# Two hybrid attention, state-space and feed-forward transformer blocks

A Trainium2 kernel in raw Bass, and a series of changes to it. Each change is traced through the code, then its result is given.

The kernel runs layers of attention, state-space mixing and feed-forward on 256 tokens of width 1024, with tokens held as two 128-row tiles. Weights stream by DMA into three `RAW` buffers; ScalarE copies each piece into one of five `HI` buffers and VectorE writes the remainder into `LO`, while activations are transposed into matching halves `xt.H` and `xt.L`. TensorE accumulates the products of these halves in PSUM, whose eight banks `mmb` and `aux` hand out four each. Every engine has one semaphore: `go` queues an instruction that increments it and returns a token of semaphore and count, and `need` queues a wait unless that count has already been met. Buffers go back to their pools together with the tokens that their next user must wait for.

## The inputs

The reference program's inputs, by name, type and shape:

~~~text
x: float32 [1, 256, 1024]
ffn1_norm: float32 [2, 1024]
ffn1_w_gate: float32 [2, 1024, 2816]
ffn1_w_up: float32 [2, 1024, 2816]
ffn1_w_down: float32 [2, 2816, 1024]
mix_norm: float32 [2, 1024]
w_in: float32 [2, 1024, 6944]
q_norm: float32 [2, 256]
w_uq: float32 [2, 256, 576]
kv_norm: float32 [2, 128]
w_ukv: float32 [2, 128, 768]
w_br_mla: float32 [2, 384, 1024]
w_br_moba: float32 [2, 384, 1024]
w_br_dil: float32 [2, 256, 1024]
w_out: float32 [2, 1024, 1024]
ffn2_norm: float32 [2, 1024]
ffn2_w_gate: float32 [2, 1024, 2816]
ffn2_w_up: float32 [2, 1024, 2816]
ffn2_w_down: float32 [2, 2816, 1024]
final_norm: float32 [1024]
ffn1_w_in_2: float32 [2, 1024, 5632]
ffn1_w_out_2: float32 [2, 2816, 1024]
ln1_g_2: float32 [2, 1024]
ln1_b_2: float32 [2, 1024]
w_mix_in_2: float32 [2, 1024, 11792]
gate_bias_2: float32 [2, 3, 1024]
diff_lambda_2: float32 [2, 4, 64]
diff_subln_g_2: float32 [2, 128]
ssm_conv_w_2: float32 [2, 4, 1536]
ssm_conv_b_2: float32 [2, 1536]
ssm_dt_bias_2: float32 [2, 16]
ssm_A_log_2: float32 [2, 16]
ssm_D_2: float32 [2, 16]
ssm_norm_g_2: float32 [2, 1024]
w_branch_2: float32 [2, 3, 1024, 1024]
w_mix_out_2: float32 [2, 1024, 1024]
ln2_g_2: float32 [2, 1024]
ln2_b_2: float32 [2, 1024]
ffn2_w_in_2: float32 [2, 1024, 5632]
ffn2_w_out_2: float32 [2, 2816, 1024]
ln3_g_2: float32 [2, 1024]
ln3_b_2: float32 [2, 1024]
~~~

## The kernel

This version passes the check below. Parts that the changes do not touch are left out, as marked.

~~~python
import math
from collections import deque
from contextlib import ExitStack
import numpy as np
import concourse.bass as bass
from concourse import mybir
F32 = mybir.dt.float32
F32R = mybir.dt.float32r
ACT = mybir.ActivationFunctionType
ALU = mybir.AluOpType
AX_X = mybir.AxisListType.X
D = 1024
DFF = 2816
NCH = DFF // 256
NEG = -1e30
PIECE = 1024
BLOCK = 2048
NRAW = 3
NHL = 5
N_IN1 = 6944
MIX2 = 11792
QA, KA, VA, ZB, XBC, DTB, QC, KC, VC, GP = (0, 1024, 2048, 3072, 4096, 5632, 5648, 6672, 7696, 8720)
ALPHA = 4.0 ** 0.25
def plan():
    pieces = []
    def gemm(key, idx, nk, ranges):
        width = sum(c1 - c0 for _, c0, c1 in ranges)
        per = PIECE // width
        for k in range(0, nk, per):
            pieces.append((key, width, [(idx, kt, ranges) for kt in range(k, min(nk, k + per))]))
    def ffn(key, l, gate, up, shift, down):
        for c in range(NCH):
            gemm((key, "up", l, c), (l,), 8,
                 [(gate, 256 * c, 256 * c + 256), (up, shift + 256 * c, shift + 256 * c + 256)])
        gemm((key, "down", l), (l,), 22, [(down, 0, 1024)])
# ... lines 36 to 77 left out
_Q = [("w_in", 416 + 128 * i) for i in range(6)] + [("w_in", 1568 + 128 * i) for i in range(12)]
QK1 = [[(n, c, c + 128) for n, c in _Q[4 * i:4 * i + 4]] for i in range(5)]
COLS = {}
ROWS = {"lam": (0, 256), "dtb": (256, 272), "alog": (272, 288), "dsk": (288, 304)}
def cols_plan():
    out, at = [], 0
    for l in (0, 1):
        for name, n in (("ffn1_norm", 8), ("mix_norm", 8), ("q_norm", 2), ("kv_norm", 1), ("ffn2_norm", 8),
                        ("diff_subln_g_2", 1), ("ssm_norm_g_2", 8), ("ssm_conv_w_2", 48), ("ssm_conv_b_2", 12)):
            out.append((name, l, at, n))
            COLS[(name, l)] = at
            at += n
    return out, at
_COLS, NCOLS = cols_plan()
VROWS = ["final"] + [(l, n) for l in (0, 1) for n in
                     ("ln1_g", "ln1_b", "gb0", "gb1", "gb2", "ln2_g", "ln2_b", "ln3_g", "ln3_b")]
def place_pieces():
    blocks, cur, used = [], [], 0
    for i, (key, width, kts) in enumerate(plan()):
        n = width * len(kts)
        if used + n > BLOCK:
            blocks.append((cur, used))
            cur, used = [], 0
        cur.append((i, used, n))
        used += n
    blocks.append((cur, used))
    return blocks
class Engine:
    def __init__(self, sem):
        self.sem, self.queue, self.n, self.met = sem, [], 0, {}
    def need(self, *tokens):
        for t in tokens:
            if t is None:
                continue
            if isinstance(t, (list, deque)):
                self.need(*t)
                continue
            sem, v = t
            if self.met.get(id(sem), 0) < v:
                self.met[id(sem)] = v
                self.queue.append(lambda e, sem=sem, v=v: e.wait_ge(sem, v))
    def go(self, fn):
        self.n += 1
        self.queue.append(lambda e, fn=fn: fn(e).then_inc(self.sem, 1))
        return (self.sem, self.n)
    def put(self, fn):
        self.queue.append(fn)
    def run(self, e):
        for fn in self.queue:
            fn(e)
class Pool:
    def __init__(self, bufs):
        self.free = deque((b, []) for b in bufs)
    def get(self):
        return self.free.popleft()
    def put(self, buf, tokens):
        self.free.append((buf, list(tokens)))
class Line:
    def __init__(self, sem, buf):
        self.sem, self.buf, self.n, self.free = sem, buf, 0, []
def bass_two_blocks(nc: bass.Bass, x, wpack, cols, rows, vrows, ident_d, bias_d, msk_d, rope_d, scratch, out):
    ctx = ExitStack()
    with ctx:
        counter = [0]
        def sbuf(shape, dt=F32, scope=ctx):
            counter[0] += 1
            return scope.enter_context(nc.sbuf_tensor(f"t{counter[0]}", shape, dt))
        def sem(name):
            return ctx.enter_context(nc.semaphore(name))
        pe, act, dve, pool = (Engine(sem(n)) for n in ("s_pe", "s_act", "s_dve", "s_pool"))
        sp = Engine(sem("s_sp"))
        psum = [ctx.enter_context(nc.psum_tensor(f"ps{i}", [128, 512], F32)) for i in range(8)]
        mmb, aux = Pool(psum[0:4]), Pool(psum[4:8])
        RAW = [sbuf([128, BLOCK]) for _ in range(NRAW)]
        HI = [sbuf([128, PIECE], F32R) for _ in range(NHL)]
        LO = [sbuf([128, PIECE], F32R) for _ in range(NHL)]
        X = [sbuf([128, D]) for _ in range(2)]
        XNB = sbuf([128, 2, D])
        XN = [XNB[:, t, :] for t in (0, 1)]
        ident = sbuf([128, 128])
        colt = sbuf([128, NCOLS])
        STAT = sbuf([128, 512])
        stat_at = [0]
        def stat(n):
            if stat_at[0] + n > 512:
                stat_at[0] = 0
            a = STAT[:, stat_at[0]:stat_at[0] + n]
            stat_at[0] += n
            return a
        class XT:
            def __init__(self, nk, scope=ctx):
                self.H = sbuf([128, nk, 256], F32R, scope)
                self.L = sbuf([128, nk, 256], F32R, scope)
                self.tok = [None] * nk
                self.free = []
        xT = XT(8)
        phalf = sbuf([128, 2])
        t_half = pool.go(lambda e: e.memset(phalf[:, :], -0.5))
        def A(out, in_, func, need=(), scale=1.0, bias=None, accum=None):
            act.need(*need)
            kw = {}
            if bias is not None:
                kw["bias"] = bias
            if accum is not None:
                kw["accum_out"] = accum
            return act.go(lambda e: e.activation(out, in_, func, scale=scale, **kw))
        def TT(out, a, b, op, need=(), eng=None):
            g = eng or dve
            g.need(*need)
            return g.go(lambda e: e.tensor_tensor(out, a, b, op))
        def TS(out, a, s1, s2, op0, op1=None, need=()):
            dve.need(*need)
            if op1 is None:
                return dve.go(lambda e: e.tensor_scalar(out, a, s1, None, op0))
            return dve.go(lambda e: e.tensor_scalar(out, a, s1, s2, op0, op1))
        def STT(out, a, s, b, op0, op1, need=()):
            dve.need(*need)
            return dve.go(lambda e: e.scalar_tensor_tensor(out=out, in0=a, scalar=s, in1=b, op0=op0, op1=op1))
        def RED(out, a, op, need=(), negate=None):
            dve.need(*need)
            return dve.go(lambda e: e.tensor_reduce(out, a, AX_X, op, negate=negate))
        def RCP(out, a, need=()):
            dve.need(*need)
            return dve.go(lambda e: e.reciprocal(out, a))
        def CP(out, a, need=()):
            dve.need(*need)
            return dve.go(lambda e: e.tensor_copy(out, a))
        def mm(out, l, r, start, stop, last=False, skip=False):
            fn = lambda e: e.matmul(out, l, r, start=start, stop=stop, skip_group_check=skip)
            return pe.go(fn) if last else pe.put(fn)
        def tr(out, in_, last=False):
            k = in_.shape[0]
            fn = lambda e: e.transpose(out, in_, ident[0:k, 0:k])
            return pe.go(fn) if last else pe.put(fn)
        def rsqrt(var, need):
            n = var.shape[-1]
            r = stat(n)
            pool.need(t_half, *need)
            return r, pool.go(lambda e: e.tensor_tensor(r, var, phalf[:, 0:n], ALU.pow))
        def bc(ap, n):
            return ap.unsqueeze(2).broadcast_to([ap.shape[0], ap.shape[1], n])
        def bc1(ap, n):
            return ap.unsqueeze(1).broadcast_to([ap.shape[0], n, ap.shape[1]])
        def once(out, in_, name):
            s = sem(name)
            sp.put(lambda e: e.dma_start(out, in_).then_inc(s, 16))
            return (s, 16)
        def load(line, out, in_, need=()):
            sp.need(*line.free, *need)
            line.free = []
            line.n += 1
            sp.put(lambda e: e.dma_start(out, in_).then_inc(line.sem, 16))
            return (line.sem, 16 * line.n)
# ... lines 231 to 240 left out
        class Stream:
# ... lines 242 to 248 left out
            def load(self):
# ... lines 250 to 252 left out
                if b >= NRAW:
                    last = blocks[b - NRAW][0][-1][0]
                    if last not in self.t_lo:
                        return
                    sp.need(self.t_hi[last], self.t_lo[last])
                used = blocks[b][1]
                src = wpack[offs[b]:offs[b] + 128 * used].rearrange("(p c) -> p c", p=128)
                dst = RAW[b % NRAW][:, 0:used]
                sp.put(lambda e: e.dma_start(dst, src).then_inc(dsem[b % NRAW], 16))
                self.t_raw[b] = (dsem[b % NRAW], 16 * (b // NRAW + 1))
                self.loaded += 1
            def halve(self, i):
                b, off, n = where[i]
                raw = RAW[b % NRAW][:, off:off + n]
                hi, lo = HI[i % NHL][:, 0:n], LO[i % NHL][:, 0:n]
                self.t_hi[i] = A(hi, raw, ACT.Copy, [self.t_raw[b], self.t_pe.get(i - NHL)])
                self.t_lo[i] = TT(lo, raw, hi.bitcast(F32), ALU.subtract,
                                  [self.t_raw[b], self.t_hi[i], self.t_pe.get(i - NHL)])
            def ahead(self):
                while self.loaded < len(blocks) and (self.loaded < NRAW or
                                                     blocks[self.loaded - NRAW][0][-1][0] in self.t_lo):
                    self.load()
            def take(self, key):
                assert pieces[self.u][0] == key, (pieces[self.u][0], key)
                self.ahead()
                while self.split < min(len(pieces), self.u + NHL - 1):
                    self.halve(self.split)
                    self.split += 1
                    self.ahead()
                i = self.u
                _, width, kts = pieces[i]
                return HI[i % NHL], LO[i % NHL], width, [kt for _, kt, _ in kts], [self.t_hi[i], self.t_lo[i]]
            def done(self, tok):
                self.t_pe[self.u] = tok
                self.u += 1
                bg_step()
        S = Stream()
        fibers = deque()
        def bg_step():
            for f in list(fibers):
                try:
                    next(f)
                except StopIteration:
                    fibers.remove(f)
        def bg_drain():
            while fibers:
                bg_step()
        def gemm(key, xt, nk, outs, need=()):
            pe.need(*need)
            seen = 0
            while seen < nk:
                hi, lo, w, kts, ready = S.take(key)
                pe.need(*ready)
                tok = None
                for i, kt in enumerate(kts):
                    pe.need(xt.tok[kt])
                    o = i * w
                    for t in (0, 1):
                        sl = slice(128 * t, 128 * t + 128)
                        for n, (xs, ws) in enumerate(((xt.H, hi), (xt.H, lo), (xt.L, hi))):
                            for ap, c0, c1 in outs[t]:
                                last = n == 2 and t == 1 and i == len(kts) - 1 and c1 == w
                                tok = mm(ap, xs[:, kt, sl], ws[:, o + c0:o + c1], kt == 0 and n == 0,
                                         kt == nk - 1 and n == 2, last)
                seen += len(kts)
                S.done(tok)
            return tok
        def gemm_w(key, xt, nk, outs, need=()):
            pe.need(*need)
            seen = 0
            while seen < nk:
                hi, lo, w, kts, ready = S.take(key)
                pe.need(*ready)
                for i, kt in enumerate(kts):
                    pe.need(xt.tok[kt])
                    for m, ap in enumerate(outs):
                        o = i * w + 128 * m
                        for n, (ws, xs) in enumerate(((hi, xt.H), (hi, xt.L), (lo, xt.H))):
                            last = n == 2 and m == len(outs) - 1 and i == len(kts) - 1
                            tok = mm(ap, ws[:, o:o + 128], xs[:, kt, :], kt == 0 and n == 0 and m % 2 == 0,
                                     kt == nk - 1 and n == 2, last, skip=True)
                seen += len(kts)
                S.done(tok)
            return tok
        def to_T(src, toks, nk, xt, gain=None, at=0):
            last = None
            for k in range(0, nk, 2):
                m = min(2, nk - k)
                ps, free = aux.get()
                pe.need(*free, *toks)
                for j in range(m):
                    for t in (0, 1):
                        last = tr(ps[:, 256 * j + 128 * t:256 * j + 128 * t + 128],
                                  src[t][:, 128 * (k + j):128 * (k + j) + 128], last=(j == m - 1 and t == 1))
                if gain is None:
                    hi = xt.H[:, at + k:at + k + m, :].rearrange("p a b -> p (a b)")
                    lo = xt.L[:, at + k:at + k + m, :].rearrange("p a b -> p (a b)")
                    t1 = A(hi, ps[:, 0:256 * m], ACT.Copy, [last, xt.free])
                    t2 = TT(lo, ps[:, 0:256 * m], hi.bitcast(F32), ALU.subtract, [last, t1, xt.free])
                else:
                    for j in range(m):
                        t1 = A(xt.H[:, at + k + j, :], ps[:, 256 * j:256 * j + 256], ACT.Copy, [last, xt.free],
                               scale=gain[:, k + j:k + j + 1])
                    for j in range(m):
                        hi, lo = xt.H[:, at + k + j, :], xt.L[:, at + k + j, :]
                        g = gain[:, k + j:k + j + 1]
                        p = ps[:, 256 * j:256 * j + 256]
                        t2 = STT(lo, p, g, hi.bitcast(F32), ALU.mult, ALU.subtract, [last, t1, xt.free])
                for j in range(m):
                    xt.tok[at + k + j] = [t1, t2]
                aux.put(ps, [t1, t2])
            return last
        def col(name, l, n):
            return colt[:, COLS[(name, l)]:COLS[(name, l)] + n]
        state = {"x": [[], []], "xn": []}
        for t in (0, 1):
            state["x"][t] = [once(X[t][:, :], x[0, 128 * t:128 * t + 128, :], f"s_x{t}")]
        t_id = once(ident[:, :], ident_d, "s_id")
        t_col = once(colt[:, :], cols, "s_col")
        S.ahead()
        def rms_to(gain, eps=1e-6):
            toks = []
            for t in (0, 1):
                ss, ms = stat(1), stat(1)
                a = A(XN[t][:, :], X[t][:, :], ACT.Square, [*state["x"][t], state["xn"]], accum=ss)
                b = TS(ms, ss, 1.0 / D, eps, ALU.mult, ALU.add, [a])
                r, c = rsqrt(ms, [b])
                toks.append(TS(XN[t][:, :], X[t][:, :], r, None, ALU.mult, need=[c]))
            state["xn"] = [to_T(XN, [*toks, t_id, t_col], 8, xT, gain)]
        def swiglu(key, l, hT, sring):
            pend = []
            def turn(c, hb, th):
                ps, free = aux.get()
                pe.need(*free, *th)
                for j in (0, 1):
                    for t in (0, 1):
                        last = tr(ps[:, 256 * j + 128 * t:256 * j + 128 * t + 128],
                                  hb[:, t, 128 * j:128 * j + 128], last=(j == 1 and t == 1))
                hi = hT.H[:, 2 * c:2 * c + 2, :].rearrange("p a b -> p (a b)")
                lo = hT.L[:, 2 * c:2 * c + 2, :].rearrange("p a b -> p (a b)")
                t1 = A(hi, ps[:, :], ACT.Copy, [last])
                t2 = TT(lo, ps[:, :], hi.bitcast(F32), ALU.subtract, [last, t1])
                hT.tok[2 * c] = hT.tok[2 * c + 1] = [t1, t2]
                aux.put(ps, [t1, t2])
                sring.put(hb, [last])
            def act_step(c, banks, tok):
                hb, free = sring.get()
                th = []
                for t in (0, 1):
                    a = A(hb[:, t, :], banks[t][:, 0:256], ACT.Silu, [tok, *free])
                    th.append(TT(hb[:, t, :], hb[:, t, :], banks[t][:, 256:512], ALU.mult, [a, tok]))
                    mmb.put(banks[t], [th[-1]])
                yield
                turn(c, hb, th)
# ... lines 407 to 427 left out
        def first(l, blk):
# ... lines 429 to 443 left out
            ffn("f2", "ffn2_norm")
        def softmax_probs(S_mm, scale, bias, bias_tok, need, tmp, nm, den, pr):
            ps, free = aux.get()
            pe.need(*free, *need)
# ... lines 448 to 460 left out
        def turn_probs(p, need, pr, pt):
            ps, free = aux.get()
            pe.need(*free, *need)
            for j in range(3):
                t0 = tr(ps[:, 128 * j:128 * j + 128], p[:, 128 * j:128 * j + 128], last=(j == 2))
            pr.put(p, [t0])
            q, f = pt.get()
            t1 = A(q[:, :], ps[:, 0:384], ACT.Copy, [t0, *f])
            aux.put(ps, [t1])
            return q, t1
        def values(q, t_q, v, dv, pt, need=()):
            ps, free = aux.get()
            pe.need(*free, t_q, *need)
            mm(ps[:, 0:dv], q[:, 0:128], v[0], True, True)
            mm(ps[:, dv:2 * dv], q[:, 128:256], v[0], True, False)
            t0 = mm(ps[:, dv:2 * dv], q[:, 256:384], v[1], False, True, True)
            pt.put(q, [t0])
            return ps, t0
        def mixer1(l, blk):
            rms_to(col("mix_norm", l, 8))
            with ExitStack() as ph:
                QK = sbuf([128, 18, 256], F32, ph)
                V = sbuf([128, 2, 1152], F32, ph)
# ... lines 484 to 493 left out
                res = {}
                fence = [*state["xn"]]
                def finish(o_view, den2, n):
                    def f(ps, t0, need):
                        r = stat(2)
                        a = RCP(r, den2, need)
                        b = TT(o_view, ps[:, 0:2 * n].rearrange("p (t d) -> p t d", t=2), bc(r, n), ALU.mult,
                               [a, t0])
                        aux.put(ps, [b])
                        return b
                    return f
                with ExitStack() as pm:
# ... lines 506 to 514 left out
                    tm = {}
                    def rope(dst, src, t, h, need):
                        cc, ss = blk["rope"][:, t, 0:32], blk["rope"][:, t, 32:64]
                        a3 = ra[:, t, 0:32 * h].rearrange("p (h d) -> p h d", h=h)
                        b3 = rb[:, t, 0:32 * h].rearrange("p (h d) -> p h d", h=h)
                        TT(a3, src, bc1(cc, h), ALU.mult, [*need, blk["t_rope"]])
                        t1 = TT(b3, src, bc1(ss, h), ALU.mult)
                        TT(dst[:, :, 0:16], a3[:, :, 0:16], b3[:, :, 16:32], ALU.subtract, [t1])
                        return TT(dst[:, :, 16:32], a3[:, :, 16:32], b3[:, :, 0:16], ALU.add), t1
                    def latents(banks, tok):
                        a, b = [], []
                        ss = stat(4)
                        for t in (0, 1):
                            A(lat[:, t, 0:256], banks[t][:, 0:256], ACT.Square, [tok, *fence],
                              accum=ss[:, 2 * t:2 * t + 1])
                            a.append(A(lat[:, t, 256:384], banks[t][:, 256:384], ACT.Square,
                                       accum=ss[:, 2 * t + 1:2 * t + 2]))
                        ms = stat(4)
                        toks = []
                        for t in (0, 1):
                            TS(ms[:, 2 * t:2 * t + 1], ss[:, 2 * t:2 * t + 1], 1.0 / 256, 1e-6, ALU.mult, ALU.add, [a[t]])
                            b.append(TS(ms[:, 2 * t + 1:2 * t + 2], ss[:, 2 * t + 1:2 * t + 2], 1.0 / 128, 1e-6,
                                        ALU.mult, ALU.add))
                            kr = lat[:, t, 384:416].unsqueeze(1)
                            tk, _ = rope(kr, banks[t][:, 384:416].unsqueeze(1), t, 1, [tok, a[t]])
                            tm["kr", t] = CP(ks[:, t, :].rearrange("p (h d) -> p h d", h=6)[:, :, 64:96],
                                             bc1(lat[:, t, 384:416], 6), [tk])
                        for t in (0, 1):
                            r, c = rsqrt(ms[:, 2 * t:2 * t + 2], [b[t]])
                            toks.append(TS(lat[:, t, 0:256], banks[t][:, 0:256], r[:, 0:1], None, ALU.mult, need=[c]))
                            toks.append(TS(lat[:, t, 256:384], banks[t][:, 256:384], r[:, 1:2], None, ALU.mult))
                            mmb.put(banks[t], [toks[-1], tm["kr", t]])
                        yield
                        to_T([lat[:, t, 0:256] for t in (0, 1)], toks, 2, cq, col("q_norm", l, 2))
                        to_T([lat[:, t, 256:384] for t in (0, 1)], toks, 1, ckv, col("kv_norm", l, 1))
                    banks, need = two()
                    tok = gemm(("mla", l), xT, 8, [[(b[:, 0:416], 0, 416)] for b in banks], need)
                    f = latents(banks, tok)
                    next(f)
                    fibers.append(f)
                    def qk_chunk(c):
                        n = 4 if c < 4 else 2
                        banks, need = two() if n == 4 else one()
                        outs = [banks[m // 2][:, 256 * (m % 2):256 * (m % 2) + 256] for m in range(n)]
                        tok = gemm_w(("qk1", l, c), xT, 8, outs, need)
                        for j, b in enumerate(banks):
                            dst = QK[:, 4 * c + 2 * j:4 * c + 2 * j + 2, :].rearrange("p a b -> p (a b)")
                            if j == 0:
                                t1 = A(dst, b[:, :], ACT.Copy, [tok])
                            else:
                                t1 = CP(dst, b[:, :], [tok])
                            mmb.put(b, [t1])
                            t_qk[4 * c + 2 * j] = t_qk[4 * c + 2 * j + 1] = t1
                    qk_chunk(0)
                    for j in (0, 1):
                        banks, need = two()
                        tok = gemm(("uq", l, j), cq, 2, [[(b[:, 0:288], 0, 288)] for b in banks], need)
                        for t in (0, 1):
                            dst = qs[:, t, 288 * j:288 * j + 288]
                            a = A(dst, banks[t][:, 0:288], ACT.Copy, [tok])
                            v3 = dst.rearrange("p (h d) -> p h d", h=3)[:, :, 64:96]
                            p3 = banks[t][:, 0:288].rearrange("p (h d) -> p h d", h=3)[:, :, 64:96]
                            b, t1 = rope(v3, p3, t, 3, [a])
                            tm["q", j, t] = b
                            mmb.put(banks[t], [a, t1])
                    for j in (0, 1):
                        banks, need = two()
                        tok = gemm(("ukv", l, j), ckv, 1, [[(b[:, 0:384], 0, 384)] for b in banks], need)
                        for t in (0, 1):
                            p3 = banks[t][:, 0:384].rearrange("p (h d) -> p h d", h=3)
                            k3 = ks[:, t, 288 * j:288 * j + 288].rearrange("p (h d) -> p h d", h=3)
                            v3 = vm[:, t, 192 * j:192 * j + 192].rearrange("p (h d) -> p h d", h=3)
                            a = A(k3[:, :, 0:64], p3[:, :, 0:64], ACT.Copy, [tok])
                            b = CP(v3, p3[:, :, 64:128], [tok, a])
                            tm["k", j, t] = [a, tm["kr", t]]
                            tm["v", j, t] = b
                            mmb.put(banks[t], [a, b])
                    def mla_heads():
                        turned, probs, pts = {}, {}, {}
                        for s in range(6 + 5):
                            if s < 6:
                                ps, free = aux.get()
                                pe.need(*free)
                                for n, src in enumerate((qs, ks)):
                                    for t in (0, 1):
                                        pe.need(tm["qk"[n], s // 3, t])
                                        t0 = tr(ps[0:96, 256 * n + 128 * t:256 * n + 128 * t + 128],
                                                src[:, t, 96 * s:96 * s + 96], last=(n == 1 and t == 1))
                                b, f = qkh.get()
                                t1 = A(b[:, :], ps[0:96, :], ACT.Copy, [t0, *f])
                                aux.put(ps, [t1])
                                turned[s] = (b, t1)
# ... lines 607 to 626 left out
                    for c in (1, 2, 3, 4):
                        qk_chunk(c)
                    for j, (c0, w) in enumerate(((0, 384), (384, 384), (768, 384))):
                        banks, need = two()
                        tok = gemm(("v1", l, j), xT, 8, [[(b[:, 0:384], 0, 384)] for b in banks], need)
                        for t in (0, 1):
                            dst = V[:, t, c0:c0 + w]
                            t1 = (A(dst, banks[t][:, 0:w], ACT.Copy, [tok]) if t == 0
                                  else CP(dst, banks[t][:, 0:w], [tok]))
                            t_v[j, t] = t1
                            mmb.put(banks[t], [t1])
                    bg_drain()
                G = sbuf([128, 2, 3072], F32, ph)
                nmd, dnd = stat(24), stat(24)
                def heads():
                    items = [("mo", h) for h in range(6)] + [("di", h) for h in range(12)]
                    probs, pts, tl = {}, {}, {}
                    last = []
                    nb = len(blk["bias"])
                    for s in range(-1, len(items) + 4):
# ... lines 647 to 757 left out
        def merge(dst, dfree, banks, tok, n, is_first, gates, t_gate, merged):
            for t in (0, 1):
                m = dst[t][:, 512 * n:512 * n + 512]
                if is_first:
                    a = TT(m, banks[t][:, :], gates[t], ALU.mult, [tok, t_gate[t], dfree])
                    mmb.put(banks[t], [a])
                else:
                    b = TT(gates[t], banks[t][:, :], gates[t], ALU.mult, [tok, t_gate[t]])
                    mmb.put(banks[t], [b])
                    a = TT(m, m, gates[t], ALU.add, [b, *merged[t]])
                merged[t] = merged[t] + [a]
        def two():
            (a, f), (b, g) = mmb.get(), mmb.get()
            return [a, b], f + g
        def one():
            a, f = mmb.get()
            return [a], f
# ... lines 775 to 784 left out
        VR = [Line(sem(f"s_vr{i}"), sbuf([128, D], F32, b2)) for i in range(2)]
        vr_at = [0]
        def vrow(name):
            line = VR[vr_at[0] % 2]
            vr_at[0] += 1
            i = VROWS.index(name)
            fence = state["x"][0] + state["x"][1] if vr_at[0] <= 2 else []
            return line, load(line, line.buf[:, :], vrows[i:i + 1, :].broadcast_to([128, D]), fence)
        def final_norm():
            line, tl = vrow("final")
            for t in (0, 1):
                ss, ms = stat(1), stat(1)
                a = A(XN[t][:, :], X[t][:, :], ACT.Square, [*state["x"][t], state["xn"]], accum=ss)
                b = TS(ms, ss, 1.0 / D, 1e-6, ALU.mult, ALU.add, [a])
                r, c = rsqrt(ms, [b])
                e = STT(X[t][:, :], X[t][:, :], r, line.buf[:, :], ALU.mult, ALU.mult, [c, tl])
                line.free.append(e)
                state["x"][t] = [e]
        def plain_to():
            state["xp"] = [to_T(X, [state["x"][0], state["x"][1], t_id], 8, xT)]
# ... lines 805 to 841 left out
        def mixer2(l):
# ... lines 843 to 848 left out
            with ExitStack() as ph:
                OA = sbuf([128, 2, 1024], F32, ph)
                OB = sbuf([128, 2, 1024], F32, ph)
                OC = XNB
# ... lines 853 to 860 left out
                QKA = R1[:, 0:4096].rearrange("p (a b) -> p a b", a=16)
                VAt = R1[:, 4096:6144].rearrange("p (a b) -> p a b", a=2)
                reg2 = ExitStack()
                Z = XN
                BC = sbuf([128, 4, 256], F32, reg2)
                XD = sbuf([128, 2, 1024], F32, reg2)
                AR = sbuf([128, 4, 256], F32, reg2)
                M = sbuf([128, 4, 384], F32, reg2)
                CB = sbuf([128, 2, 384], F32, reg2)
                cacc = Pool([sbuf([128, 256], F32, reg2) for _ in range(3)])
                ROT = Pool([sbuf([128, 512], F32, reg2) for _ in range(2)])
# ... lines 872 to 878 left out
                def scalars():
                    d3 = s_lam[:, :].rearrange("p (a b) -> p a b", a=2)
                    l4 = rw[:, 0:256].rearrange("p (a c b) -> p a c b", a=2, c=2)
                    a = TT(d3, l4[:, :, 0, :], l4[:, :, 1, :], ALU.mult, [t_rw, fence])
                    sd = stat(2)
                    b = RED(sd, d3, ALU.add, [a])
                    es = stat(2)
                    c = A(es, sd, ACT.Exp, [b])
# ... lines 887 to 899 left out
                def dts():
# ... lines 901 to 906 left out
                    b = A(w[:, :], z[:, :], ACT.Abs, [a])
                    b = A(w[:, :], w[:, :], ACT.Exp, [b], scale=-1.0)
                    b = A(w[:, :], w[:, :], ACT.Ln, [b], bias=1.0)
                    d2 = dtt[:, :, :].rearrange("p t h -> p (t h)")
                    tk["dt"] = STT(d2, z[:, :], 0.0, w[:, :], ALU.max, ALU.add, [b])
                    c = TT(dA[:, :, :], dtt[:, :, :], bc1(aneg, 2), ALU.mult, [tk["dt"], tk["an"]])
                    yield
                    ps, free = aux.get()
                    pe.need(*free, c, t_u64)
                    for t in (0, 1):
                        a = mm(ps[0:16, 128 * t:128 * t + 128], dA[:, t, :], U64[:, :], True, True, t == 1)
                    a = A(arow[:, :], ps[0:16, 0:256], ACT.Copy, [a])
                    aux.put(ps, [a])
                    tk["arow"] = a
                    sp.need(a, scr_line.free)
                    scr_line.n += 1
                    sp.put(lambda e: e.dma_start(scratch[l], arow[:, :]).then_inc(scr_line.sem, 16))
                    tk["scr"] = (scr_line.sem, 16 * scr_line.n)
                    yield
                    ps, free = aux.get()
                    pe.need(*free, a)
                    for t in (0, 1):
                        b = tr(ps[:, 16 * t:16 * t + 16], arow[:, 128 * t:128 * t + 128], last=(t == 1))
                    c = CP(acol[:, :, :].rearrange("p t h -> p (t h)"), ps[:, 0:32], [b])
                    aux.put(ps, [c])
                    tk["acol"] = c
                f = dts()
                next(f)
                fibers.append(f)
                t_bc, t_xd, t_ob = [None] * 4, [None] * 4, [None] * 4
                def conv_tile(ct, src, prev):
                    acc, free = cacc.get()
                    w = colt[:, COLS[("ssm_conv_w_2", l)] + 4 * ct:COLS[("ssm_conv_w_2", l)] + 4 * ct + 4]
                    b = colt[:, COLS[("ssm_conv_b_2", l)] + ct:COLS[("ssm_conv_b_2", l)] + ct + 1]
                    a = A(acc[:, :], src, ACT.Identity, [tk["xbc"], *free, fence, prev], scale=w[:, 3:4], bias=b)
                    for s in (1, 2, 3):
                        a = STT(acc[:, s:256], src[:, 0:256 - s], w[:, 3 - s:4 - s], acc[:, s:256], ALU.mult, ALU.add,
                                [a])
                    return acc, a
                def xbc_chunk(c):
                    banks, need = two()
                    outs = [banks[m // 2][:, 256 * (m % 2):256 * (m % 2) + 256] for m in range(4)]
                    tk["xbc"] = gemm_w(("xbc", l, c), xT, 8, outs, need)
                    def post():
                        a = None
                        for m in range(4):
                            if c == 2:
                                acc, a = conv_tile(8 + m, outs[m], a)
                                t_bc[m] = A(BC[:, m, :], acc[:, :], ACT.Silu, [a])
                                cacc.put(acc, [t_bc[m]])
                                if m % 2:
                                    mmb.put(banks[m // 2], [a])
                                if m % 2:
                                    yield
                                continue
                            acc, a = conv_tile(4 * c + m, outs[m], a)
                            if m % 2:
                                mmb.put(banks[m // 2], [a])
                            b = A(acc[:, :], acc[:, :], ACT.Silu, [a])
                            ct = 4 * c + m
                            ps, free = aux.get()
                            pe.need(*free, b)
                            for t in (0, 1):
                                e = tr(ps[:, 128 * t:128 * t + 128], acc[:, 128 * t:128 * t + 128], last=(t == 1))
                            cacc.put(acc, [e])
                            for t in (0, 1):
                                p3 = ps[:, 128 * t:128 * t + 128].rearrange("p (h d) -> p h d", h=2)
                                o3 = OB[:, t, 128 * ct:128 * ct + 128].rearrange("p (h d) -> p h d", h=2)
                                x3 = XD[:, t, 128 * ct:128 * ct + 128].rearrange("p (h d) -> p h d", h=2)
                                TT(o3, p3, bc(rw[:, 288 + 2 * ct:290 + 2 * ct], 64), ALU.mult, [e, t_rw])
                                tk["xd"] = TT(x3, p3, bc(dtt[:, t, 2 * ct:2 * ct + 2], 64), ALU.mult, [tk["dt"]])
                            aux.put(ps, [tk["xd"]])
                            yield
# ... lines 980 to 984 left out
                def z_post(banks, tok, n):
                    for t in (0, 1):
                        a = A(Z[t][:, 512 * n:512 * n + 512], banks[t][:, :], ACT.Silu, [tok, state["xn"]])
                        mmb.put(banks[t], [a])
                        tk["z", n, t] = a
                    yield
                def ssd():
# ... lines 992 to 1002 left out
                    for q in range(4):
                        hs = slice(4 * q, 4 * q + 4)
                        g = q // 2
                        src = scratch[l, 4 * q:4 * q + 4, :].unsqueeze(0).broadcast_to([128, 4, 256])
                        ta = load(ar_line, AR[:, :, :], src, [tk["scr"]])
                        base = TS(cadd[:, 0, hs], acol[:, 0, hs], -1.0, None, ALU.mult, need=[tk["acol"]])
                        b4 = TS(cadd[:, 4, hs], acol[:, 1, hs], -1.0, None, ALU.mult)
                        CP(cadd[:, 1, hs], cadd[:, 0, hs], [base])
                        c5 = CP(cadd[:, 5, hs], cadd[:, 4, hs], [b4])
                        tot = lambda c: AR[:, :, 64 * c + 63]
                        lowp = slice(0, 64)
# ... lines 1014 to 1016 left out
                        a = TT(cadd[lowp, 5, hs], cadd[lowp, 5, hs], AR[lowp, :, 64 * 2 + 63], ALU.add, [a])
                        for k, tc in enumerate((0, 1, 2, 3, 2, 3)):
                            b = TT(M[:, :, 64 * k:64 * k + 64], AR[:, :, 64 * tc:64 * tc + 64],
                                   bc(cadd[:, k, hs], 64), ALU.add, [a, tk.get("mfree")])
# ... lines 1021 to 1025 left out
                        yield
                        b = TT(M[:, :, :], M[:, :, :], bc1(CB[:, g, :], 4), ALU.mult, [a, tk["cb", g]])
                        yield
                        ps, free = aux.get()
# ... lines 1030 to 1062 left out
                        pass
                bg_drain()
                fibers.append(ssd())
                def rope_chunk(name, n, base):
                    banks, need = two()
                    tok = gemm((name, l, n), xT, 8, [[(b[:, :], 0, 512)] for b in banks], need)
                    def post():
                        done, bufs = [], []
                        for t in (0, 1):
                            buf, free = ROT.get()
                            a = A(buf[:, :], banks[t][:, :], ACT.Copy, [tok, *free])
                            p3 = banks[t][:, :].rearrange("p (h d) -> p h d", h=8)[:, :, 0:16]
                            d3 = buf[:, :].rearrange("p (h d) -> p h d", h=8)
                            a3 = rt[0][:, :].rearrange("p (h d) -> p h d", h=8)
                            b3 = rt[1][:, :].rearrange("p (h d) -> p h d", h=8)
                            TT(a3, p3, bc1(rope2[:, t, 0:16], 8), ALU.mult, [tok, t_rope2, a, tk.get("rt")])
                            b = TT(b3, p3, bc1(rope2[:, t, 16:32], 8), ALU.mult)
                            mmb.put(banks[t], [b])
                            TT(d3[:, :, 0:8], a3[:, :, 0:8], b3[:, :, 8:16], ALU.subtract, [b])
                            tk["rt"] = TT(d3[:, :, 8:16], a3[:, :, 8:16], b3[:, :, 0:8], ALU.add)
                            done.append(tk["rt"])
                            bufs.append(buf)
                        yield
                        for k in (0, 2):
                            ps, free = aux.get()
                            pe.need(*free, *done)
                            for j in (0, 1):
                                for t in (0, 1):
                                    a = tr(ps[:, 256 * j + 128 * t:256 * j + 128 * t + 128],
                                           bufs[t][:, 128 * (k + j):128 * (k + j) + 128], last=(j == 1 and t == 1))
                            hh = base + 4 * n + k
                            b = A(QKA[:, hh:hh + 2, :].rearrange("p a b -> p (a b)"), ps[:, :], ACT.Copy, [a])
                            aux.put(ps, [b])
                            tk["qka", hh] = tk["qka", hh + 1] = b
                        for t in (0, 1):
                            ROT.put(bufs[t], [a])
# ... lines 1099 to 1105 left out
                def v_chunk(name, n, dst):
                    banks, need = two()
                    tok = gemm((name, l, n), xT, 8, [[(b[:, :], 0, 512)] for b in banks], need)
                    for t in (0, 1):
                        o = dst[:, t, 512 * n:512 * n + 512]
                        a = A(o, banks[t][:, :], ACT.Copy, [tok]) if t else CP(o, banks[t][:, :], [tok])
                        mmb.put(banks[t], [a])
                        tk[name, n, t] = a
# ... lines 1114 to 1119 left out
                QKC = sbuf([128, 16, 256], F32, reg3)
                VCt = sbuf([128, 2, 1024], F32, reg3)
                def heads_a():
                    st, w_, pts = {}, {}, {}
                    for s in range(16 + 5):
                        if s >= 5 and s % 2 == 1 and (s - 5) // 2 < 8:
                            h = (s - 5) // 2
                            q, tq = pts[h]
# ... lines 1128 to 1188 left out
                G = R1[:, :].rearrange("p (a b) -> p a b", a=2)
# ... lines 1190 to 1305 left out
        def once2(out, in_, name):
            sp.need(*fence_b2)
            return once(out, in_, name)
# ... lines 1309 to 1344 left out
    def three(fn):
        return np.concatenate([fn(q, k), fn(q + 128, k), fn(q + 128, k + 128)], axis=1)
# ... lines 1347 to 1374 left out
def kernel(**inputs):
# ... lines 1376 to 1411 left out
    args = [nc.dram_tensor(k, v.shape, _mybir.dt.from_np(v.dtype), kind="ExternalInput").ap()
            for k, v in arrays.items()]
    scratch = nc.dram_tensor("scratch", (2, 16, 256), _mybir.dt.float32, kind="Internal").ap()
    out = nc.dram_tensor("out_0", (1, 256, 1024), _mybir.dt.float32, kind="ExternalOutput").ap()
# ... lines 1416 to 1419 left out
~~~

## The check

Each version is built for the chip and then run in the instruction-level simulator with its race detector on. The run must end, and the outputs must be finite and agree with the reference within bounds. A version can fail by a data race (a PSUM bank conflict among them), a semaphore race, a deadlock, NaN or inf, wrong values, a read of memory that it has not written, or a refusal by the build. The simulator fills memory that was never written with NaN and refuses most reads of bytes that still belong to an earlier tile.

## Change 1, to the kernel above

~~~diff
--- before.py
+++ after.py
@@ -309,11 +309,11 @@
                     o = i * w
                     for t in (0, 1):
                         sl = slice(128 * t, 128 * t + 128)
-                        for n, (xs, ws) in enumerate(((xt.H, hi), (xt.H, lo), (xt.L, hi))):
+                        for n, (xs, ws) in enumerate(((xt.H, hi), (xt.H, lo), (xt.L, hi), (xt.L, lo))):
                             for ap, c0, c1 in outs[t]:
-                                last = n == 2 and t == 1 and i == len(kts) - 1 and c1 == w
+                                last = n == 3 and t == 1 and i == len(kts) - 1 and c1 == w
                                 tok = mm(ap, xs[:, kt, sl], ws[:, o + c0:o + c1], kt == 0 and n == 0,
-                                         kt == nk - 1 and n == 2, last)
+                                         kt == nk - 1 and n == 3, last)
                 seen += len(kts)
                 S.done(tok)
             return tok
~~~

`gemm` now adds a fourth product, `xt.L` times `lo`, to each accumulation and moves the stop flag and the semaphore increment to it. Two things are to be checked: whether the start and stop flags still open and close each accumulation group exactly once, and whether `tok` comes from a matmul issued after every read of `hi`, `lo` and `xt` in the piece.

Take the call in `rope_chunk`: one range `(b[:, :], 0, 512)` per `t`, eight k-tiles, and `PIECE // width` of 2, so four pieces. Each bank receives 8 × 4 = 32 matmuls. `kt == 0 and n == 0` is true for the first of them only, and `kt == nk - 1 and n == 3` for the 32nd only. `t` selects the bank, so neither start clears the other group's written-bits.

A piece issues 2 × 2 × 4 = 16 matmuls, and `last` is true only at `i` 1, `t` 1, `n` 3, the sixteenth. There is still one increment per piece. The Trainium skill's page "TensorE: Matmul & The Clock Gate" states that matmuls complete in program order, so `tok` covers every read of `hi`, `lo` and `xt`, and `halve` waits for it through `t_pe`.

The new operands are ready too: `ready` holds the token of `lo`, and `xt.tok[kt]` holds `t2`, the writer of `xt.L`. The added product completes (H + L)(hi + lo), so the sum moves toward the exact one.

Verdict: it passes the check.

Result: the version passed the check.

## Change 2, to the kernel above

~~~diff
--- before.py
+++ after.py
@@ -938,7 +938,7 @@
                     acc, free = cacc.get()
                     w = colt[:, COLS[("ssm_conv_w_2", l)] + 4 * ct:COLS[("ssm_conv_w_2", l)] + 4 * ct + 4]
                     b = colt[:, COLS[("ssm_conv_b_2", l)] + ct:COLS[("ssm_conv_b_2", l)] + ct + 1]
-                    a = A(acc[:, :], src, ACT.Identity, [tk["xbc"], *free, fence, prev], scale=w[:, 3:4], bias=b)
+                    a = A(acc[:, :], src, ACT.Identity, [tk["xbc"], *free, fence], scale=w[:, 3:4], bias=b)
                     for s in (1, 2, 3):
                         a = STT(acc[:, s:256], src[:, 0:256 - s], w[:, 3 - s:4 - s], acc[:, s:256], ALU.mult, ALU.add,
                                 [a])
~~~

The first activation in `conv_tile` no longer waits for `prev`, the last `STT` of the preceding tile in the same chunk. Two things are to be checked: whether ScalarE's read of one half of a bank and VectorE's reads of the other half are safe without that wait, and whether the tokens from `cacc` alone protect `acc` until its earlier readers finish.

`outs[m]` is half `m % 2` of `banks[m // 2]`. In each tile the `Identity` reads its half on ScalarE, then three `STT`s, chained by `[a]`, read it on VectorE, and the last is returned as `a`. Before the next tile both arms of `post` queue a ScalarE `Silu` with `[a]`: into `BC` when `c == 2`, in place otherwise. That wait stands in ScalarE's queue ahead of the next `Identity`, so the last `STT` is complete before the other half is read. `need` queued nothing for `prev`, because `met` already held its count. The next tile's `STT`s wait for their own `Identity`, so the bank has one reader at a time.

For `acc`, `cacc.put(acc, [t_bc[m]])` hands on the `Silu` that read it. `cacc.put(acc, [e])` hands on the second transpose, queued behind `pe.need(*free, b)`, where `b` is the `Silu`. Either token comes after the `STT`s and every other reader, and `*free` makes the next `Identity` on that buffer wait for it.

Verdict: it passes the check.

Result: the version passed the check.

## Change 3, to the kernel above

~~~diff
--- before.py
+++ after.py
@@ -585,7 +585,7 @@
                             k3 = ks[:, t, 288 * j:288 * j + 288].rearrange("p (h d) -> p h d", h=3)
                             v3 = vm[:, t, 192 * j:192 * j + 192].rearrange("p (h d) -> p h d", h=3)
                             a = A(k3[:, :, 0:64], p3[:, :, 0:64], ACT.Copy, [tok])
-                            b = CP(v3, p3[:, :, 64:128], [tok, a])
+                            b = CP(v3, p3[:, :, 64:128], [tok])
                             tm["k", j, t] = [a, tm["kr", t]]
                             tm["v", j, t] = b
                             mmb.put(banks[t], [a, b])
~~~

The VectorE copy of the value columns into `vm` now waits only for the matmul token `tok`, and not for the ScalarE copy of the key columns into `ks`. Two things are to be checked: whether both engines may read `banks[t]` with no order between them, and whether every reader of `ks` and the next user of `banks[t]` wait for `a` by another path.

`banks[t]` is a `[128, 512]` fp32 tensor, one 2048-byte bank. `p3` covers three heads of 128 columns: ScalarE reads columns 0 to 63 of each head into `ks`, VectorE reads 64 to 127 into `vm`, both on partitions 0 to 127. Both copies now wait for `tok` alone. `a` is queued directly ahead of `b`, so nothing earlier in VectorE's queue counts it.

When `tok` arrives for `j` 0, `t` 0, the two copies may run together. The Trainium skill's page "PSUM — Partial Sum Buffer" states that two engines in one bank and quadrant at once collide, reads against reads and disjoint columns included, and that colliding reads mostly return wrong data. All four quadrants overlap here.

The second place holds. `tm["k", j, t]` keeps `a`, and `mla_heads` waits for it with `pe.need(tm["qk"[n], s // 3, t])` before transposing `ks`. `mmb.put(banks[t], [a, b])` gives both tokens to the bank's next user. The collision between the two reads remains, on the chip too.

Verdict: it fails with a data race.

Result: the version failed with a data race.

~~~text
PsumBankConflict: PSUM bank conflict (core 0): DVE READ(ps2) and the earlier Activation READ(ps2) both use PSUM bank 2, partitions 0-31, and nothing orders them: the earlier instruction is Activation instruction #146 and engine DVE is only synchronized with Activation instructions through #145. Two engines may not access one 2048-byte PSUM bank within the same 32-partition quadrant at the same time, reads included and whether or not their bytes overlap (here partitions 0-127 on Activation and 0-127 on DVE): the bank is one single-ported RAM per partition and the hardware does not arbitrate. On trn2 the NEFF runs to completion and NRT reports TRAINIUM_NC_ERROR_TYPE_PSUM_COLLISION (NRT_EXEC_COMPLETED_WITH_ERR, code 1004), a colliding read can return corrupted data and a colliding Activation or DVE write is mostly dropped; measured for every pairing of a PE write, an Activation read or write and a DVE read or write in one block, clean across quadrants and across banks. Order the two with a semaphore wait, or put them on different banks. (neuron-cc's scheduler fences such pairs, in a pass concourse does not run; Tile serializes the accesses to each PSUM bank.)
[cut]
~~~

## Change 4, on top of change 2

~~~diff
--- before.py
+++ after.py
@@ -351,12 +351,10 @@
                     t2 = TT(lo, ps[:, 0:256 * m], hi.bitcast(F32), ALU.subtract, [last, t1, xt.free])
                 else:
                     for j in range(m):
-                        t1 = A(xt.H[:, at + k + j, :], ps[:, 256 * j:256 * j + 256], ACT.Copy, [last, xt.free],
-                               scale=gain[:, k + j:k + j + 1])
-                    for j in range(m):
                         hi, lo = xt.H[:, at + k + j, :], xt.L[:, at + k + j, :]
                         g = gain[:, k + j:k + j + 1]
                         p = ps[:, 256 * j:256 * j + 256]
+                        t1 = A(hi, p, ACT.Copy, [last, xt.free], scale=g)
                         t2 = STT(lo, p, g, hi.bitcast(F32), ALU.mult, ALU.subtract, [last, t1, xt.free])
                 for j in range(m):
                     xt.tok[at + k + j] = [t1, t2]
@@ -536,7 +534,7 @@
                             b.append(TS(ms[:, 2 * t + 1:2 * t + 2], ss[:, 2 * t + 1:2 * t + 2], 1.0 / 128, 1e-6,
                                         ALU.mult, ALU.add))
                             kr = lat[:, t, 384:416].unsqueeze(1)
-                            tk, _ = rope(kr, banks[t][:, 384:416].unsqueeze(1), t, 1, [tok, a[t]])
+                            tk, _ = rope(kr, banks[t][:, 384:416].unsqueeze(1), t, 1, [tok])
                             tm["kr", t] = CP(ks[:, t, :].rearrange("p (h d) -> p h d", h=6)[:, :, 64:96],
                                              bc1(lat[:, t, 384:416], 6), [tk])
                         for t in (0, 1):
@@ -585,7 +583,7 @@
                             k3 = ks[:, t, 288 * j:288 * j + 288].rearrange("p (h d) -> p h d", h=3)
                             v3 = vm[:, t, 192 * j:192 * j + 192].rearrange("p (h d) -> p h d", h=3)
                             a = A(k3[:, :, 0:64], p3[:, :, 0:64], ACT.Copy, [tok])
-                            b = CP(v3, p3[:, :, 64:128], [tok, a])
+                            b = CP(v3, p3[:, :, 64:128], [tok])
                             tm["k", j, t] = [a, tm["kr", t]]
                             tm["v", j, t] = b
                             mmb.put(banks[t], [a, b])
@@ -934,7 +932,7 @@
                 next(f)
                 fibers.append(f)
                 t_bc, t_xd, t_ob = [None] * 4, [None] * 4, [None] * 4
-                def conv_tile(ct, src, prev):
+                def conv_tile(ct, src):
                     acc, free = cacc.get()
                     w = colt[:, COLS[("ssm_conv_w_2", l)] + 4 * ct:COLS[("ssm_conv_w_2", l)] + 4 * ct + 4]
                     b = colt[:, COLS[("ssm_conv_b_2", l)] + ct:COLS[("ssm_conv_b_2", l)] + ct + 1]
@@ -948,10 +946,10 @@
                     outs = [banks[m // 2][:, 256 * (m % 2):256 * (m % 2) + 256] for m in range(4)]
                     tk["xbc"] = gemm_w(("xbc", l, c), xT, 8, outs, need)
                     def post():
-                        a = None
+                        got = []
                         for m in range(4):
                             if c == 2:
-                                acc, a = conv_tile(8 + m, outs[m], a)
+                                acc, a = conv_tile(8 + m, outs[m])
                                 t_bc[m] = A(BC[:, m, :], acc[:, :], ACT.Silu, [a])
                                 cacc.put(acc, [t_bc[m]])
                                 if m % 2:
@@ -959,7 +957,7 @@
                                 if m % 2:
                                     yield
                                 continue
-                            acc, a = conv_tile(4 * c + m, outs[m], a)
+                            acc, a = conv_tile(4 * c + m, outs[m])
                             if m % 2:
                                 mmb.put(banks[m // 2], [a])
                             b = A(acc[:, :], acc[:, :], ACT.Silu, [a])
@@ -1075,12 +1073,11 @@
                             d3 = buf[:, :].rearrange("p (h d) -> p h d", h=8)
                             a3 = rt[0][:, :].rearrange("p (h d) -> p h d", h=8)
                             b3 = rt[1][:, :].rearrange("p (h d) -> p h d", h=8)
-                            TT(a3, p3, bc1(rope2[:, t, 0:16], 8), ALU.mult, [tok, t_rope2, a, tk.get("rt")])
+                            TT(a3, p3, bc1(rope2[:, t, 0:16], 8), ALU.mult, [tok, t_rope2, a])
                             b = TT(b3, p3, bc1(rope2[:, t, 16:32], 8), ALU.mult)
                             mmb.put(banks[t], [b])
                             TT(d3[:, :, 0:8], a3[:, :, 0:8], b3[:, :, 8:16], ALU.subtract, [b])
-                            tk["rt"] = TT(d3[:, :, 8:16], a3[:, :, 8:16], b3[:, :, 0:8], ALU.add)
-                            done.append(tk["rt"])
+                            done.append(TT(d3[:, :, 8:16], a3[:, :, 8:16], b3[:, :, 0:8], ALU.add))
                             bufs.append(buf)
                         yield
                         for k in (0, 2):
~~~

The change merges the two gain loops of `to_T` and drops waits in `latents`, the `vm` copy and `rope_chunk`, along with `conv_tile`'s unused `prev` argument. Two things are to be checked: whether each ScalarE and VectorE pair left unordered on one PSUM bank, as on `ps` in `to_T`, is harmless, and whether `rt[0]` and `rt[1]` are rewritten only after their earlier reads.

In `to_T` the merged loop queues, per `j`, a ScalarE copy and then an `STT`. `ps` is one 2048-byte bank, half per `j`, on all 128 partitions. The `STT` for 0 waits for copy 0. Copy 1 waits for `[last, xt.free]`, already met for copy 0, so it can read the bank while that `STT` does. In the version it starts from, both `STT`s waited for copy 1. Two engines now share a bank and its quadrants unordered, and a chip can return wrong data.

`mixer1` opens with `rms_to`, so this is met before its other edits. There `rope` stays safe behind the `TS` that waits for `a[t]`, but the `vm` copy is a second fault: it reads its bank with no wait for ScalarE's `a`.

In `rope_chunk` the `TT` for `t` 1 rewrites `rt[0]` with waits on `tok`, `t_rope2` and `a` only. VectorE's latest wait on `s_dve` is `[b]`, which counts neither the subtract nor the add that read `rt`. That third fault lies in `mixer2`, in the second block.

Verdict: it fails with a data race.

Result: the version failed with a data race.

~~~text
PsumBankConflict: PSUM bank conflict (core 0): DVE READ(ps4) and the earlier Activation READ(ps4) both use PSUM bank 4, partitions 0-31, and nothing orders them: the earlier instruction is Activation instruction #4 and engine DVE is only synchronized with Activation instructions through #3. Two engines may not access one 2048-byte PSUM bank within the same 32-partition quadrant at the same time, reads included and whether or not their bytes overlap (here partitions 0-127 on Activation and 0-127 on DVE): the bank is one single-ported RAM per partition and the hardware does not arbitrate. On trn2 the NEFF runs to completion and NRT reports TRAINIUM_NC_ERROR_TYPE_PSUM_COLLISION (NRT_EXEC_COMPLETED_WITH_ERR, code 1004), a colliding read can return corrupted data and a colliding Activation or DVE write is mostly dropped; measured for every pairing of a PE write, an Activation read or write and a DVE read or write in one block, clean across quadrants and across banks. Order the two with a semaphore wait, or put them on different banks. (neuron-cc's scheduler fences such pairs, in a pass concourse does not run; Tile serializes the accesses to each PSUM bank.)
[cut]
~~~

## Change 5, to the kernel above

~~~diff
--- before.py
+++ after.py
@@ -1079,8 +1079,7 @@
                             b = TT(b3, p3, bc1(rope2[:, t, 16:32], 8), ALU.mult)
                             mmb.put(banks[t], [b])
                             TT(d3[:, :, 0:8], a3[:, :, 0:8], b3[:, :, 8:16], ALU.subtract, [b])
-                            tk["rt"] = TT(d3[:, :, 8:16], a3[:, :, 8:16], b3[:, :, 0:8], ALU.add)
-                            done.append(tk["rt"])
+                            done.append(TT(d3[:, :, 8:16], a3[:, :, 8:16], b3[:, :, 0:8], ALU.add))
                             bufs.append(buf)
                         yield
                         for k in (0, 2):
~~~

`rope_chunk` no longer stores the token of its last `TT` in `tk["rt"]` and appends it straight to `done`, while the first `TT` still calls `tk.get("rt")`. Two things are to be checked: whether `rt[0]` and `rt[1]` are overwritten only after the preceding reads of them have finished, and whether `done` still makes the transposes wait for every write to both `ROT` buffers.

`rt[0]` and `rt[1]` back `a3` and `b3` for both values of `t`. Let `TT(b3, ...)` for `t` 0 have count N. The subtract waits for `[b]` and is N + 1, the add is N + 2, and both read `a3`. Next on VectorE is the `TT` for `t` 1 that rewrites `a3`. Its waits are a TensorE token, `t_rope2`, ScalarE's `a`, and `tk.get("rt")`. The `t` loop neither yields nor stores `tk["rt"]`, so that value is `None` or older than N + 1. `a` waits for `tok` and `*free`, older too.

VectorE is thus known complete through N, and the write over `rt[0]` is unordered against the subtract's read. The Trainium skill's page "VectorE: DVE Perf Modes" says that the drain is no data-visibility fence; it measures damage for a read behind a write, so what breaks here is the detector's rule.

`done` still receives both add tokens. Each add follows its subtract and, through `a`, the ScalarE copy, so the transposes wait for both `ROT` buffers.

Verdict: it fails with a data race.

Result: the version failed with a data race.

~~~text
RaceCondition: Single-core race (core 0)
WRITE(t138) without proper synchronization with prior op READ(t138) which is DVE instruction #1320, but this WRITE is only synchronized with DVE instructions through #1319.
Prior Instruction I-8305 : DVE TensorTensor wait:S[s_dve]>=1319 out=[dt.float32@t136_set:[[512, 128], [64, 8], [1, 8]]] in=[dt.float32@t138_set:[[128, 128], [16, 8], [1, 8]], dt.float32@t139_set+8:[[128, 128], [16, 8], [1, 8]]] op=AluOpType.subtract  update:S[s_dve]++1
Current Instruction I-8308 : DVE TensorTensor wait:S[s_act]>=1042 out=[dt.float32@t138_set:[[128, 128], [1, 128]]] in=[dt.float32@ps0_set:[[512, 128], [64, 8], [1, 16]], dt.float32@t110_set+32:[[64, 128], [0, 8], [1, 16]]] op=AluOpType.mult  update:S[s_dve]++1
~~~
